# A change to a kernel

A Trainium2 kernel in raw Bass. Each change is traced through the code before it is run; then its result is given, and at the end why.

## The inputs

From the reference program:

~~~python
D_MODEL = 1024
BATCH = 1
SEQ = 256
DEPTH = 2
CHUNK = 64
Q_BLOCK = 128
N_A_LAYERS = DEPTH // 2
N_B_LAYERS = DEPTH - N_A_LAYERS
CONV_WIDTH = 31
N_HEADS = 8
QK_NOPE_DIM = 128
QK_ROPE_DIM = 64
QK_DIM = QK_NOPE_DIM + QK_ROPE_DIM
V_HEAD_DIM = 128
KV_LORA_RANK = D_MODEL // 4
Q_LORA_RANK = 3 * KV_LORA_RANK // 2
ROPE_THETA = 10000.0
SOFTMAX_SCALE = QK_DIM ** -0.5
N_GROUPS = 4
EXPERTS_PER_GROUP = 8
N_EXPERTS = N_GROUPS * EXPERTS_PER_GROUP
TOP_K_IN_GROUP = 2
D_EXPERT = D_MODEL // 2
EPS = 1e-6
MASK_VALUE = -1e30
kernel_name = "conv_mla_yoco_hier_moe_block"
_drawn_inputs = setup_inputs
def setup_inputs(seed: int = 0) -> dict:
    key = jax.random.key(seed)
    ks = iter(jax.random.split(key, 40))
    def nrm(shape, scale):
        return jax.random.normal(next(ks), shape, jnp.float32) * scale
    def gain(shape):
        return 1.0 + nrm(shape, 0.05)
    D, NA, NB, L = D_MODEL, N_A_LAYERS, N_B_LAYERS, DEPTH
    x = nrm((BATCH, SEQ, D), 1.0)
    offsets = jax.random.randint(next(ks), (BATCH, 1), 0, 64) * CHUNK
    positions = (jnp.arange(SEQ, dtype=jnp.int32)[None, :] + offsets).astype(jnp.int32)
    return {
        "x": x,
        "positions": positions,
        "a_norm_g": gain((NA, D)),
        "a_pw1_w": nrm((NA, D, 2 * D), D ** -0.5),
        "a_pw1_b": nrm((NA, 2 * D), 0.01),
        "a_dw_w": nrm((NA, CONV_WIDTH, D), CONV_WIDTH ** -0.5),
        "a_dw_b": nrm((NA, D), 0.01),
        "a_ln_g": gain((NA, D)),
        "a_ln_b": nrm((NA, D), 0.01),
        "a_pw2_w": nrm((NA, D, D), D ** -0.5),
        "a_pw2_b": nrm((NA, D), 0.01),
        "kv_norm_g": gain((D,)),
        "w_dkv": nrm((D, KV_LORA_RANK), D ** -0.5),
        "kv_latent_g": gain((KV_LORA_RANK,)),
        "w_kr": nrm((D, QK_ROPE_DIM), D ** -0.5),
        "w_ukv": nrm((KV_LORA_RANK, N_HEADS * (QK_NOPE_DIM + V_HEAD_DIM)), KV_LORA_RANK ** -0.5),
        "k_norm_g": gain((QK_DIM,)),
        "b_norm_g": gain((NB, D)),
        "w_dq": nrm((NB, D, Q_LORA_RANK), D ** -0.5),
        "q_latent_g": gain((NB, Q_LORA_RANK)),
        "w_uq": nrm((NB, Q_LORA_RANK, N_HEADS * QK_DIM), Q_LORA_RANK ** -0.5),
        "q_norm_g": gain((NB, QK_DIM)),
        "w_o": nrm((NB, N_HEADS * V_HEAD_DIM, D), (N_HEADS * V_HEAD_DIM) ** -0.5),
        "ffn_norm_g": gain((L, D)),
        "w_group": nrm((L, D, N_GROUPS), D ** -0.5),
        "b_group": nrm((L, N_GROUPS), 0.01),
        "w_router": nrm((L, D, N_EXPERTS), D ** -0.5),
        "b_router": nrm((L, N_EXPERTS), 0.01),
        "w_gate_up": nrm((L, N_EXPERTS, D, 2 * D_EXPERT), D ** -0.5),
        "w_down": nrm((L, N_EXPERTS, D_EXPERT, D), D_EXPERT ** -0.5),
    }
def setup_inputs(seed=0):
    import zlib
    import numpy as np
    out = dict(_drawn_inputs(seed))
    spreads = {}
    factors = {'a_pw1_b': 4.057,
     'a_ln_b': 4.956,
     'a_pw2_b': 2.751,
     'kv_latent_g': 2.836,
     'k_norm_g': 4.324,
     'b_norm_g': 3.982,
     'q_latent_g': 3.818,
     'q_norm_g': 3.104,
     'b_group': 3.074,
     'b_router': 3.521}
    for name, (base, spread) in spreads.items():
        noise = np.random.default_rng([zlib.crc32(name.encode()), seed]).standard_normal(out[name].shape)
        drawn = base * np.exp(spread * noise) if base else spread * noise
        out[name] = jnp.asarray(drawn.astype(out[name].dtype))
    for name, factor in factors.items():
        out[name] = (out[name] * factor).astype(out[name].dtype)
    return out
~~~

## The kernel

This version passes the check below. Parts that the changes do not touch are left out, as marked.

~~~python
from contextlib import ExitStack
import numpy as np
import concourse.bass as bass
from concourse import mybir
ALU = mybir.AluOpType
ACT = mybir.ActivationFunctionType
F32 = mybir.dt.float32
F32R = mybir.dt.float32r
I32 = mybir.dt.int32
AX_X = mybir.AxisListType.X
P = 128
EPS = 1e-6
NEG = 1e30
CAP = 64
# ... lines 15 to 17 left out
GROUPS = 4
SPLIT = 5
def trunk_kernel(nc: bass.Bass, a, out):
    _, S, D = a["x"].shape
    L, NE, _, FF2 = a["w_gate_up"].shape
    F = FF2 // 2
    TT = S // P
    KD = D // P
    KF = F // P
# ... lines 27 to 30 left out
    ROPE = a["w_kr"].shape[1]
    HR = ROPE // 2
    QK = a["k_norm_g"].shape[0]
    NOPE = QK - ROPE
# ... lines 35 to 37 left out
    NR = GROUPS + NE
    PASSES = -(-S // CAP)
    PAIRS = NE // 2
    HALF = 512
    assert TT == 2 and D == 2 * HALF and NOPE == P and DV == P and PAIR == P and KF * P == F and NE == 32
    with ExitStack() as ctx:
        def sb(name, shape, dt=F32):
            return ctx.enter_context(nc.sbuf_tensor(name, shape, dt))
        def sem(name):
            return ctx.enter_context(nc.semaphore(name))
        bank = [ctx.enter_context(nc.psum_tensor(f"bank{i}", [P, HALF], F32)) for i in range(8)]
# ... lines 49 to 64 left out
        xn = sb("xn", [P, TT, D])
        xT = sb("xT", [P, KD, S])
        NC_ = PASSES * NE + 2
        ident = sb("ident", [P, P])
        upto = sb("upto", [P, P])
        ones = sb("ones", [P, P])
# ... lines 71 to 78 left out
        wr = sb("wr", [P, L, KD, NR])
        br = sb("br", [P, L, NR])
        qk_gr = sb("qk_gr", [P, 2, ROPE])
        mask = sb("mask", [P, S])
        inv_freq = sb("inv_freq", [P, HR])
        pos_i = sb("pos_i", [P, TT], I32)
# ... lines 85 to 93 left out
        gex = sb("gex", [P, TT, GROUPS])
        gsm = sb("gsm", [P, TT])
        gw = sb("gw", [P, TT])
# ... lines 97 to 100 left out
        oh1 = sb("oh1", [P, TT, NE])
        oh2 = sb("oh2", [P, TT, NE])
# ... lines 103 to 105 left out
        w1 = sb("w1", [P, TT])
        w2 = sb("w2", [P, TT])
        picked = sb("picked", [P, TT, NE])
        slot = sb("slot", [P, TT, NC_])
        gate = sb("gate", [P, TT, NC_])
        cmx = sb("cmx", [P, 4])
        npairs_i = sb("npairs_i", [P, 1], I32)
        gate_c = sb("gate_c", [P, 1])
# ... lines 114 to 124 left out
        with ExitStack() as sparse:
            def moe_sb(name, shape, dt=F32):
                return sparse.enter_context(nc.sbuf_tensor(name, shape, dt))
            x_hi, x_lo = moe_sb("x_hi", [P, TT, D], F32R), moe_sb("x_lo", [P, TT, D], F32R)
# ... lines 129 to 132 left out
            pickT = moe_sb("pickT", [P, S], F32R)
# ... lines 134 to 138 left out
        sil = xT_flat[:, n_hid:n_hid + KF * CAP].rearrange("p (k c) -> p k c", k=KF)
# ... lines 140 to 161 left out
        pw2_b_row = view(7168, D)
# ... lines 163 to 165 left out
        krh = view(5120, TT, H, ROPE)
        qrr = view(6144, TT, H, ROPE)
# ... lines 168 to 179 left out
        cn = xn[:, 0, :]
        ckv_n = xn[:, 0, 0:TT * RKV].rearrange("p (t c) -> p t c", t=TT)
        cq_n = xn[:, 1, 0:TT * RQ].rearrange("p (t c) -> p t c", t=TT)
        kr_raw = xn[:, 0, 512:512 + TT * ROPE].rearrange("p (t c) -> p t c", t=TT)
        kr_rot = xn[:, 0, 640:640 + TT * ROPE].rearrange("p (t c) -> p t c", t=TT)
        sq_tmp = xT2[:, 0:6, :].rearrange("p a b -> p (a b)")
        rot_tmp = [view(13312 + i * 512, TT, H, HR) for i in range(4)]
# ... lines 187 to 190 left out
        for name, ap, n in (
# ... lines 192 to 195 left out
            ("k_gn", a["k_norm_g"][0:NOPE], 1), ("q_gn", a["q_norm_g"][0][0:NOPE], 1),
# ... lines 197 to 203 left out
        def over(ap, n):
            return ap.unsqueeze(2).to_broadcast([P, ap.shape[1], n])
# ... lines 206 to 209 left out
        def head_block(n):
# ... lines 211 to 213 left out
            return (dst[0:ROPE if rot else P, 4 * hg:4 * hg + 4, t * P:(t + 1) * P], rot,
# ... lines 215 to 223 left out
        x_in, w_pw1 = sem("x_in"), [sem(f"w_pw1_{i}") for i in range(KD)]
        w_pw2 = sem("w_pw2")
        rows_in, small_in, small2_in = sem("rows_in"), sem("small_in"), sem("small2_in")
        zeroed, const_ready = sem("zeroed"), sem("const_ready")
        cols_tr, cols_ready = sem("cols_tr"), sem("cols_ready")
        dve_step = sem("dve_step")
        rn_ready = sem("rn_ready")
        ssq, rms_ready, xn_ready, tr_done, xT_ready = sem("ssq"), sem("rms_ready"), sem("xn_ready"), sem("tr_done"), sem("xT_ready")
        h_ready = [sem(f"h_ready{i}") for i in range(5)]
        xT2_ready = sem("xT2_ready")
        pw1_done, sg_ready, u_ready, u_zero = sem("pw1_done"), sem("sg_ready"), sem("u_ready"), sem("u_zero")
        tap_done, diag_ready, pe_conv_done = sem("tap_done"), sem("diag_ready"), sem("pe_conv_done")
        conv_done, mean_done, diff_ready = sem("conv_done"), sem("mean_done"), sem("diff_ready")
        sq_ready, var_done, lstd_ready, dn_ready = sem("sq_ready"), sem("var_done"), sem("lstd_ready"), sem("dn_ready")
        c_ready, pw2_done, hb_ready = sem("c_ready"), sem("pw2_done"), sem("hb_ready")
# ... lines 239 to 244 stand in the diff
                "unit_in0", "unit_in1", "unit_in2", "unit_in3", "unit_in4", "unit_in5",
                "chunk_free", "hi_ready", "lo_ready", "pick_ready", "pw_ready", "g_done", "xg_ready", "xtr_done", "xhi_ready",
                "xs_ready", "u_ready", "sum_done", "silu_done", "hid_ready", "down_done", "pair_done", "y_ready",
                "back_done", "pickT_ready", "y_hi_ready", "s_done", "s_added")})
        w_c, w_uq, w_ukv, w_o = sem("w_c"), sem("w_uq"), sem("w_ukv"), sem("w_o")
        ang_ready, trig = sem("ang_ready"), sem("trig")
        c_done, csq, crms_ready, cn_ready = sem("c_done"), sem("csq"), sem("crms_ready"), sem("cn_ready")
        ctr_done, cT_ready = sem("ctr_done"), sem("cT_ready")
        kvmm_done, kv_evac, qmm_done, q_evac = sem("kvmm_done"), sem("kv_evac"), sem("qmm_done"), sem("q_evac")
        kr_ready = sem("kr_ready")
        kss_ready, krms_ready, k_ready = sem("kss_ready"), sem("krms_ready"), sem("k_ready")
        qss_ready, qrms_ready, q_ready = sem("qss_ready"), sem("qrms_ready"), sem("q_ready")
        hd_tr, hd_dve, hd_act = sem("hd_tr"), sem("hd_dve"), sem("hd_act")
        sc_done, smax_ready, exp_done, p_ready = sem("sc_done"), sem("smax_ready"), sem("exp_done"), sem("p_ready")
        ptr_done, pT_dve, pT_act = sem("ptr_done"), sem("pT_dve"), sem("pT_act")
        o_done, o_dve, o_act, wo_done = sem("o_done"), sem("o_dve"), sem("o_act"), sem("wo_done")
        out_done = sem("out_done")
        block = ctx.enter_context(nc.Block())
        @block.sync
        def _(sp):
# ... lines 265 to 267 left out
            for i in range(KD):
                c0 = (i % 2) * D + (i // 2) * 2 * P
# ... lines 270 to 276 left out
            def experts(l, first):
# ... lines 278 to 281 left out
                sp.wait_ge(npairs_ready, l + 1)
                n_pairs = sp.value_load(npairs_i[0:1, 0:1], min_val=PAIRS, max_val=PAIRS * PASSES)
                with sp.Fori(1, n_pairs) as it:
                    ex = (it % PAIRS) * 2
                    for u in range(6):
                        if u == 2:
                            sp.wait_ge(e["down_done"], it)
                        elif u == 5:
                            sp.wait_ge(e["pair_done"], it + 1)
# ... lines 291 to 293 left out
                return n_pairs
# ... lines 295 to 299 left out
            sp.dma_start(gain, a["ffn_norm_g"][0:1].to_broadcast([P, D])).then_inc(gain_in, 16)
# ... lines 301 to 303 left out
            sp.dma_start(w_dkvr_sb[:, :, RKV:RKV + ROPE], a["w_kr"].rearrange("(k p) c -> p k c", p=P)).then_inc(w_c, 16)
# ... lines 305 to 308 left out
            sp.wait_ge(E[0]["pair_done"], n0 + 1)
            sp.dma_start(w_o_sb, a["w_o"][0].rearrange("(k p) c -> p k c", p=P)).then_inc(w_o, 16)
            def first_after_attention(u):
                if u == 0:
                    sp.wait_ge(qmm_done, 6)
                    sp.wait_ge(kvmm_done, 8)
                    sp.dma_start(gain, a["ffn_norm_g"][1:2].to_broadcast([P, D])).then_inc(gain_in, 16)
# ... lines 316 to 325 left out
        def _(pool):
            nc.gpsimd.memset(ident[:, :], 0.0).then_inc(zeroed, 1)
            nc.gpsimd.memset(upto[:, :], 1.0).then_inc(zeroed, 1)
            nc.gpsimd.memset(mask[:, :], 0.0).then_inc(zeroed, 1)
# ... lines 330 to 333 left out
            nc.gpsimd.affine_select(out=upto[:, :], in_=upto[:, :], compare_op=ALU.is_ge, fill=0.0, base=0,
                                    pattern=[[1, P]], channel_multiplier=-1).then_inc(const_ready, 1)
            nc.gpsimd.memset(mask[0:CHUNK, S - CHUNK:S], -NEG).then_inc(const_ready, 1)
            nc.gpsimd.memset(ones[:, :], 1.0).then_inc(const_ready, 1)
            nc.gpsimd.memset(mean_w[:, :], 1.0 / D).then_inc(const_ready, 1)
            nc.gpsimd.memset(eps_c[:, :], EPS).then_inc(const_ready, 1)
            nc.gpsimd.memset(slot[:, :, :], -1.0).then_inc(const_ready, 1)
            nc.gpsimd.memset(gate[:, :, :], 0.0).then_inc(const_ready, 1)
            nc.gpsimd.iota(iota_i[:, :], pattern=[[1, CAP]], base=0, channel_multiplier=0).then_inc(const_ready, 1)
            for half in range(2):
                nc.gpsimd.affine_select(out=both[:, :], in_=both[:, :], compare_op=ALU.not_equal, fill=1.0, base=-half * CAP,
                                        pattern=[[-1, CAP]], channel_multiplier=1).then_inc(const_ready, 1)
                pool.wait_ge(const_ready, 10 + half)
            nc.gpsimd.memset(u_sb[:, :, 0:PAD], 0.0).then_inc(u_zero, 1)
            pool.wait_ge(small_in, 16)
            pool.wait_ge(xn_ready, 2)
            for t in range(TT):
                nc.gpsimd.tensor_tensor(h[:, t, :], h[:, t, :], pw2_b_row, ALU.add).then_inc(hb_ready, 1)
        @block.scalar
        def _(act):
# ... lines 354 to 369 stand in the diff
                        act.wait_ge(x_in, 16)
                        act.wait_ge(const_ready, 11)
                    else:
                        act.wait_ge(h_ready[i], 2 * t + 2)
                    nc.scalar.activation(xn[:, t, :], h[:, t, :], ACT.Square,
                                         accum_out=ss[:, t:t + 1]).then_inc(ssq, 1)
# ... lines 376 to 381 stand in the diff
            act.wait_ge(cols_ready, 1)
            diags = iter(range(N_PE * CW))
            for m in range(KD):
                act.wait_ge(pw1_done, m + 1)
                if m >= 2:
# ... lines 387 to 397 left out
            act.wait_ge(var_done, 1)
            nc.scalar.activation(std_t, bank[1][:, 0:S], ACT.Sqrt, bias=eps_c[:, :]).then_inc(lstd_ready, 1)
            for m in range(KD):
                act.wait_ge(dn_ready, m + 1)
                nc.scalar.activation(cv[:, m, :], cv[:, m, :], ACT.Silu, scale=col("ln_g", m), bias=col("ln_b", m)).then_inc(c_ready, 1)
# ... lines 403 to 417 stand in the diff
                            act.wait_ge(e[f"unit_in{c // 4 + c // 8}"], 16 * it + 16)
                        if c % 8 >= SPLIT:
                            act.wait_ge(e["chunk_free"], 16 * it + 8 + c - SPLIT + 1)
                        elif c % 8 < 8 - SPLIT:
                            act.wait_ge(e["chunk_free"], 16 * it + c + SPLIT + 1)
                        nc.scalar.copy(w_hi[:, c % 8 % SPLIT, :], raw[:, raw_at(c), :]).then_inc(e["hi_ready"], 1)
                def out_of(banks, dst, wait, n, done):
                    act.wait_ge(e[wait], n)
                    nc.scalar.copy(dst[:, 0:HALF], bank[banks][:, :])
                    nc.scalar.copy(dst[:, HALF:D], bank[banks + 1][:, :]).then_inc(e[done], 1)
                def gated_high(n):
                    act.wait_ge(e["pair_done"], n)
                    act.wait_ge(e["pickT_ready"], n)
                    for b in range(2):
                        ins = nc.scalar.activation(y_hi[:, b * HALF:(b + 1) * HALF], bank[2 + b][:, :], ACT.Copy, scale=gate_c[:, :])
                    ins.then_inc(e["y_hi_ready"], 1)
                def silu(n):
                    act.wait_ge(e["sum_done"], n)
                    nc.scalar.activation(sil[:, :, :], bank[0][:, 0:KF * CAP].rearrange("p (k c) -> p k c", k=KF),
                                         ACT.Silu).then_inc(e["silu_done"], 1)
                def tokens_high(n):
                    act.wait_ge(e["xtr_done"], n)
                    for b in range(2):
# ... lines 441 to 451 stand in the diff
                    high(it, 8, 10)
                    silu(2 * it + 1)
                    act.wait_ge(e["back_done"], it + 1)
                    nc.scalar.copy(gate_c[:, :], bank[1][:, S:S + 1])
                    nc.scalar.copy(pickT[:, :], bank[1][:, 0:S]).then_inc(e["pickT_ready"], 1)
                    high(it, 10, 16)
                    out_of(0, u_rows, "chunk_free", 16 * it + 24, "u_ready")
# ... lines 459 to 464 stand in the diff
            for b in range(4):
                act.wait_ge(xT_ready, 8 + b + 1)
                t, kh = b // 2, b % 2
                for j in range(4):
                    k = 4 * kh + j
# ... lines 470 to 479 left out
            for t in range(TT):
# ... lines 481 to 483 left out
                nc.scalar.activation(sc_junk(4 + t, ROPE), bank[4 + t][:, RKV:RKV + ROPE], ACT.Square, scale=rn[:, t:t + 1],
# ... lines 485 to 487 left out
            for t in range(TT):
                act.wait_ge(q_evac, 3 * t + 3)
                for hh in range(H):
                    i = t * H + hh
                    nc.scalar.activation(arena[:, 9216 + i * QK:9216 + (i + 1) * QK], q_h[:, t, hh, :], ACT.Square,
                                         accum_out=ss_h[:, 1, i:i + 1]).then_inc(qss_ready, 1)
            act.wait_ge(qss_ready, TT * H)
            nc.scalar.activation(r_h[:, 1, :], ss_h[:, 1, :], ACT.Sqrt, scale=1.0 / QK, bias=eps_c[:, :]).then_inc(qrms_ready, 1)
            act.wait_ge(kr_ready, 1)
            for t in range(TT):
                for ch in range(4):
                    act.wait_ge(kvmm_done, 4 * t + ch + 1)
                    src = bank[4 + ch][:, :].rearrange("p (h w d) -> p h w d", h=2, w=2)
                    for w in range(2):
                        i = t * H + 2 * ch + w
                        nc.scalar.activation(arena[:, 9216 + i * NOPE:9216 + (i + 1) * NOPE], src[:, w, 0, :], ACT.Square,
                                             accum_out=ss_h[:, 0, i:i + 1]).then_inc(kss_ready, 1)
                    nc.scalar.copy(k_tok[:, t, 2 * ch:2 * ch + 2, :], src[:, :, 0, :])
                    nc.scalar.copy(v_tok[:, t, 2 * ch:2 * ch + 2, :], src[:, :, 1, :]).then_inc(kv_evac, 1)
                act.wait_ge(kss_ready, (t + 1) * H)
                nc.scalar.activation(r_h[:, 0, t * H:(t + 1) * H], ss_h[:, 0, t * H:(t + 1) * H], ACT.Sqrt, scale=1.0 / QK,
                                     bias=ss_kr[:, t:t + 1]).then_inc(krms_ready, 1)
            for n in range(1, 16, 2):
                act.wait_ge(hd_tr, n + 1)
                dst, rot, g = head_block(n)
                if rot:
                    nc.scalar.copy(dst, bank[n % 8][0:ROPE, :].rearrange("p (h q) -> p h q", h=4)).then_inc(hd_act, 1)
# ... lines 515 to 517 left out
            for t in range(TT):
                act.wait_ge(smax_ready, t + 1)
                for hh in range(H):
                    sc = (sc0 if t == 0 else sc1)[:, hh, :]
                    nc.scalar.activation(sc, sc, ACT.Exp, bias=smax[:, t, hh:hh + 1],
                                         accum_out=ssum[:, t, hh:hh + 1]).then_inc(exp_done, 1)
                for n in ((1,), (3, 5))[t]:
                    act.wait_ge(ptr_done, n + 1)
                    nc.scalar.copy(prob_block(n), bank[prob_bank(n)][:, :].rearrange("p (a q) -> p a q", a=4)).then_inc(pT_act, 1)
                act.wait_ge(o_done, 2 * t + 2)
                nc.scalar.copy(oT[:, 4:8, t * P:(t + 1) * P], bank[1][:, :].rearrange("p (h q) -> p h q", h=4)).then_inc(o_act, 1)
            experts(1)
        @block.tensor
        def _(pe):
# ... lines 532 to 538 left out
            def norm(i):
                for b in range(4):
                    t, kh = b // 2, b % 2
                    if i == 0:
                        pe.wait_ge(xn_ready, t + 1)
                    else:
                        pe.wait_ge(h_ready[i], b + 1)
                    for j in range(4):
                        k = 4 * kh + j
                        ins = nc.tensor.transpose(bank[b][:, j * P:(j + 1) * P], (xn if i == 0 else h)[:, t, k * P:(k + 1) * P], ident[:, :])
# ... lines 549 to 590 left out
            def experts(l):
                e = E[l]
                norm(1 + 2 * l)
                if l == 0:
                    pe.wait_ge(small2_in, 16 * (4 * L + 4))
                pe.wait_ge(xT_ready, 4 * (2 + 2 * l))
                for t in range(TT):
                    for k in range(KD):
                        ins = nc.tensor.matmul(bank[4][:, t * CAP:t * CAP + NR], xT[:, k, t * P:(t + 1) * P], wr[:, l, k, :],
                                               start=(k == 0), stop=(k == KD - 1))
                ins.then_inc(logits_done, 1)
# ... lines 602 to 610 stand in the diff
                        for i, (t, part) in enumerate(((0, x_hi), (0, x_lo), (1, x_hi), (1, x_lo))):
                            ins = nc.tensor.matmul(bank[4 + b][:, :], pick[:, t, :], part[:, t, b * HALF:(b + 1) * HALF],
                                                   start=(i == 0), stop=(i == 3))
                    ins.then_inc(e["g_done"], 1)
                def tokens_across(n):
                    pe.wait_ge(e["xg_ready"], n)
# ... lines 617 to 620 left out
                def gate_up(it, stationary, first, last):
                    for c in range(first, last):
                        pe.wait_ge(e["lo_ready"], 16 * it + c + 1)
                        for part in (w_hi, w_lo):
                            for b in range(2):
                                ins = nc.tensor.matmul(bank[b][:, :], stationary[:, c - first, :],
                                                       part[:, c % 8 % SPLIT, b * HALF:(b + 1) * HALF],
                                                       start=(c == first and part is w_hi), stop=(c == last - 1 and part is w_lo))
                        ins.then_inc(e["chunk_free"], 1)
# ... lines 630 to 635 left out
                def add_parts(n):
                    pe.wait_ge(e["u_ready"], n)
                    for m in range(2 * KF):
                        ins = nc.tensor.matmul(bank[0][:, m * CAP:(m + 1) * CAP], u_rows[:, m * P:(m + 1) * P], both[:, :],
                                               start=True, stop=True)
                    ins.then_inc(e["sum_done"], 1)
                def scatter(j, it, added, base):
# ... lines 643 to 647 left out
                    for y in (y_hi, y_lo):
                        ins = nc.tensor.matmul(bank[6 + j % 2][:, :], pickT[:, t * P:(t + 1) * P],
                                               y[:, hf * HALF:(hf + 1) * HALF], start=(y is y_hi), stop=(y is y_lo))
                    ins.then_inc(e["s_done"], 1)
                def way_back(n):
# ... lines 653 to 655 left out
                    for t in range(TT):
                        ins = nc.tensor.matmul(bank[1][:, S:S + 1], pw[:, t, :], ones[:, 0:1], start=(t == 0), stop=(t == TT - 1))
# ... lines 658 to 661 left out
                pe.wait_ge(npairs_ready, l + 1)
                n_pairs = pe.value_load(npairs_i[0:1, 0:1], min_val=PAIRS, max_val=PAIRS * PASSES)
                with pe.Fori(0, n_pairs) as it:
# ... lines 665 to 675 left out
                    pe.wait_ge(e["pickT_ready"], it + 2)
# ... lines 677 to 682 left out
                    down(1, e["pair_done"])
# ... lines 684 to 788 left out
        def _(dve):
            dve_n = [0]
            V = nc.vector
            def link(ins):
                dve_n[0] += 1
                ins.then_inc(dve_step, 1)
                dve.wait_ge(dve_step, dve_n[0])
# ... lines 796 to 802 left out
            def across(i, g):
                for b in range(4):
                    t, kh = b // 2, b % 2
                    dve.wait_ge(tr_done, 4 * i + b + 1)
                    V.tensor_tensor(xT[:, 4 * kh:4 * kh + 4, t * P:(t + 1) * P], bank[b][:, :].rearrange("p (k q) -> p k q", k=4),
                                    over(col(g, 4 * kh, 4), P), ALU.mult).then_inc(xT_ready, 1)
            def inverse_rms(i):
                dve.wait_ge(rms_ready, i + 1)
                V.reciprocal(rn[:, :], rms[:, 0:2]).then_inc(rn_ready, 1)
            inverse_rms(0)
            dve.wait_ge(rn_ready, 1)
            for t in range(TT):
                V.tensor_scalar(xn[:, t, :], h[:, t, :], rn[:, t:t + 1], None, ALU.mult).then_inc(xn_ready, 1)
# ... lines 816 to 818 left out
            p1 = float(np.float32(np.floor(TWO_PI * 2 ** 8) / 2 ** 8))
            p2 = float(np.floor((TWO_PI - p1) * 2 ** 20) / 2 ** 20)
            p3 = float(np.float32(TWO_PI - p1 - p2))
            dve.wait_ge(small2_in, 16 * (4 * L + 4))
            link(V.tensor_copy(pos_f[:, :], pos_i[:, :]))
            for t in range(TT):
                ins = V.tensor_scalar(ang[:, t, :], inv_freq[:, :], pos_f[:, t:t + 1], None, ALU.mult)
            link(ins)
            link(V.tensor_scalar(ang_k[:, :, :], ang[:, :, :], 1.0 / TWO_PI, None, ALU.mult))
            link(V.tensor_scalar(ang_k[:, :, :], ang_k[:, :, :], MAGIC, None, ALU.add))
            link(V.tensor_scalar(ang_k[:, :, :], ang_k[:, :, :], -MAGIC, None, ALU.add))
            for part in (p1, p2):
                link(V.scalar_tensor_tensor(out=ang[:, :, :], in0=ang_k[:, :, :], scalar=-part, in1=ang[:, :, :],
                                            op0=ALU.mult, op1=ALU.add))
            link(V.scalar_tensor_tensor(out=ang[:, :, :], in0=ang_k[:, :, :], scalar=-p3, in1=ang[:, :, :],
                                        op0=ALU.mult, op1=ALU.add))
            PI_IN = float(np.nextafter(np.float32(np.pi), np.float32(0)))
            V.tensor_scalar(ang[:, :, :], ang[:, :, :], PI_IN, -PI_IN, ALU.min, ALU.max).then_inc(ang_ready, 1)
            dve.wait_ge(u_zero, 1)
            def glu(m):
                dve.wait_ge(sg_ready, m + 1)
                V.scalar_tensor_tensor(out=u_sb[:, m, PAD:PAD + S], in0=bank[4 + m % 4][:, 0:S], scalar=col("pw1_b", m),
                                       in1=sg[:, m % 2, :], op0=ALU.add, op1=ALU.mult).then_inc(u_ready, 1)
            taps, last_tap = 0, {}
            for m0 in range(0, KD - N_PE, 2):
# ... lines 844 to 847 left out
                for w in range(CW):
# ... lines 849 to 851 left out
                    for m in (m0, m0 + 1):
                        if w == 0:
                            ins = V.tensor_scalar(cv[:, m, :], u_sb[:, m, 0:S], dwT[:, m, 0:1], col("dw_b", m), ALU.mult, ALU.add)
                        else:
                            dve.wait_ge(tap_done, last_tap[m])
                            ins = V.scalar_tensor_tensor(out=cv[:, m, :], in0=u_sb[:, m, w:w + S], scalar=dwT[:, m, w:w + 1],
                                                         in1=cv[:, m, :], op0=ALU.mult, op1=ALU.add)
# ... lines 859 to 864 left out
            for i in range(N_PE):
                m = KD - N_PE + i
                dve.wait_ge(pe_conv_done, i + 1)
                V.tensor_scalar(cv[:, m, :], bank[2 + i][:, 0:S], col("dw_b", m), None, ALU.add).then_inc(conv_done, 1)
# ... lines 869 to 873 left out
            link(V.reciprocal(rstd_t, std_t))
# ... lines 875 to 877 left out
            for j in range(4):
                t, hf = j // 2, j % 2
                dve.wait_ge(pw2_done, j + 1)
                V.tensor_tensor(h[:, t, hf * HALF:(hf + 1) * HALF], bank[4 + j][:, :], h[:, t, hf * HALF:(hf + 1) * HALF],
                                ALU.add).then_inc(h_ready[1], 1)
            def experts(l):
                e = E[l]
                across(1 + 2 * l, f"ffn_norm_g{l}")
                inverse_rms(1 + 2 * l)
                dve.wait_ge(rn_ready, 2 + 2 * l)
                dve.wait_ge(gain_in, 16 * (l + 1))
                for t in range(TT):
                    V.scalar_tensor_tensor(out=xn[:, t, :], in0=h[:, t, :], scalar=rn[:, t:t + 1], in1=gain,
                                           op0=ALU.mult, op1=ALU.mult).then_inc(xn_ready, 1)
# ... lines 892 to 897 stand in the diff
                    ins = V.scalar_tensor_tensor(out=lg[:, t, :], in0=bank[4][:, t * CAP:t * CAP + NR], scalar=rn[:, t:t + 1],
                                                 in1=br[:, l, :], op0=ALU.mult, op1=ALU.add)
                link(ins)
                link(V.tensor_reduce(gmx[:, :], lg[:, :, 0:G], AX_X, ALU.max))
                V.tensor_tensor(gex[:, :, :], lg[:, :, 0:G], over(gmx[:, :], G), ALU.subtract).then_inc(gexp_in, 1)
                link(V.tensor_tensor(geq[:, :, :], lg[:, :, 0:G], over(gmx[:, :], G), ALU.is_equal))
                link(V.tensor_tensor(geq[:, :, :], geq[:, :, :], iota_m[:, 0:G].unsqueeze(1).to_broadcast([P, TT, G]), ALU.mult))
                link(V.tensor_reduce(gix[:, :], geq[:, :, :], AX_X, ALU.min))
                link(V.tensor_tensor(geq[:, :, :], iota_m[:, 0:G].unsqueeze(1).to_broadcast([P, TT, G]), over(gix[:, :], G), ALU.is_equal))
                link(V.tensor_scalar(geq[:, :, :], geq[:, :, :], NEG, -NEG, ALU.mult, ALU.add))
                link(V.tensor_tensor(em[:, :, :].rearrange("p t (g x) -> p t g x", g=G),
                                     lg[:, :, G:NR].rearrange("p t (g x) -> p t g x", g=G),
                                     geq[:, :, :].unsqueeze(3).to_broadcast([P, TT, G, EG]), ALU.add))
                im = iota_m[:, 0:NE].unsqueeze(1).to_broadcast([P, TT, NE])
                for mx, oh in ((mx1, oh1), (mx2, oh2)):
                    link(V.tensor_reduce(mx[:, :], em[:, :, :], AX_X, ALU.max))
                    link(V.tensor_tensor(eeq[:, :, :], em[:, :, :], over(mx[:, :], NE), ALU.is_equal))
                    link(V.tensor_tensor(eeq[:, :, :], eeq[:, :, :], im, ALU.mult))
                    link(V.tensor_reduce(eix[:, :], eeq[:, :, :], AX_X, ALU.min))
                    link(V.tensor_tensor(oh[:, :, :], im, over(eix[:, :], NE), ALU.is_equal))
                    if mx is mx1:
                        link(V.scalar_tensor_tensor(out=em[:, :, :], in0=oh[:, :, :], scalar=-2 * NEG, in1=em[:, :, :],
# ... lines 920 to 948 stand in the diff
                        V.tensor_tensor(w_lo[:, c % 8 % SPLIT, :], raw[:, raw_at(c), :], w_hi[:, c % 8 % SPLIT, :],
                                        ALU.subtract).then_inc(e["lo_ready"], 1)
                def one_hot(n):
                    for s in range(2):
                        for t in range(TT):
                            ins = V.tensor_scalar(pick[:, t, s * CAP:(s + 1) * CAP], iota[:, :],
                                                  slot[:, t, bass.ds(2 * n + s, 1)], None, ALU.is_equal)
                    ins.then_inc(e["pick_ready"], 1)
                def gated(n):
                    for s in range(2):
                        for t in range(TT):
                            ins = V.tensor_scalar(pw[:, t, s * CAP:(s + 1) * CAP], iota[:, :],
                                                  slot[:, t, bass.ds(2 * n + s, 1)], gate[:, t, bass.ds(2 * n + s, 1)],
                                                  ALU.is_equal, ALU.mult)
                    ins.then_inc(e["pw_ready"], 1)
                def tokens_low(n):
                    dve.wait_ge(e["xhi_ready"], n)
                    for b in range(2):
                        ins = V.tensor_tensor(xs[:, :, 4 * b:4 * b + 4, CAP:PAIR].rearrange("p s k c -> p k s c"),
                                              bank[4 + b][:, :].rearrange("p (k s c) -> p k s c", k=4, s=2),
                                              xs[:, :, 4 * b:4 * b + 4, 0:CAP].rearrange("p s k c -> p k s c"), ALU.subtract)
                    ins.then_inc(e["xs_ready"], 1)
                def hidden(n, s):
                    dve.wait_ge(e["silu_done"], n)
                    V.tensor_tensor(hid[:, s, :, s * CAP:(s + 1) * CAP], sil[:, :, :],
                                    bank[0][:, KF * CAP:2 * KF * CAP].rearrange("p (k c) -> p k c", k=KF),
                                    ALU.mult).then_inc(e["hid_ready"], 1)
                def gated_low(n):
                    dve.wait_ge(e["y_hi_ready"], n)
                    for b in range(2):
                        ins = V.scalar_tensor_tensor(out=y_lo[:, b * HALF:(b + 1) * HALF], in0=bank[2 + b][:, :], scalar=gate_c[:, :],
                                                     in1=y_hi[:, b * HALF:(b + 1) * HALF], op0=ALU.mult, op1=ALU.subtract)
                    ins.then_inc(e["y_ready"], 1)
                def add_scattered(j, it, added):
                    t, hf = j // 2, j % 2
# ... lines 984 to 1004 stand in the diff
                    add_scattered(0, it, e["s_added"])
                    add_scattered(1, it, e["s_added"])
                    low(it, 8, 9)
                    hidden(2 * it + 1, 0)
                    add_scattered(2, it, e["s_added"])
                    add_scattered(3, it, e["s_added"])
                    low(it, 9, 13)
                    dve.wait_ge(e["back_done"], it + 1)
                    one_hot(it + 1)
# ... lines 1014 to 1019 stand in the diff
            experts(0)
            across(2, "b_norm_g")
            inverse_rms(2)
            dve.wait_ge(trig, 2)
            link(V.tensor_tensor(cos[:, :, :], cos[:, :, :], cos[:, :, :], ALU.mult))
            link(V.tensor_scalar(cos[:, :, :], cos[:, :, :], -2.0, 1.0, ALU.mult, ALU.add))
            dve.wait_ge(crms_ready, 1)
            link(V.reciprocal(rr[:, 2:4], rms[:, 2:4]))
# ... lines 1028 to 1030 left out
            def latents(dst, b, g, w, n):
                dve.wait_ge(ctr_done, n)
                V.tensor_tensor(dst, bank[b][:, 0:w * S].rearrange("p (k q) -> p k q", k=w), over(g, S), ALU.mult).then_inc(cT_ready, 1)
# ... lines 1034 to 1036 left out
            link(V.reciprocal(rr[:, 0:2], rms[:, 0:2]))
            for t in range(TT):
                V.tensor_scalar(kr_raw[:, t, :], bank[4 + t][:, RKV:RKV + ROPE], rn[:, t:t + 1], None, ALU.mult)
                V.tensor_scalar(ckv_n[:, t, :], bank[4 + t][:, 0:RKV], rn[:, t:t + 1], rr[:, t:t + 1], ALU.mult,
                                ALU.mult).then_inc(cn_ready, 1)
            V.tensor_scalar(ss_kr[:, :], ss_kr[:, :], 1.0 / QK, EPS, ALU.mult, ALU.add).then_inc(kr_ready, 1)
            def rotate(dst, src, shape, tmp):
                def like(x):
                    return x if len(shape) == 3 else x.unsqueeze(2).to_broadcast([P, TT, H, HR])
                lo, hi = (slice(0, HR), slice(HR, ROPE))
# ... lines 1047 to 1054 left out
                link(V.tensor_tensor(pick_(dst, hi), tmp[2], tmp[3], ALU.add))
# ... lines 1056 to 1062 left out
            link(V.tensor_tensor(kr_raw, kr_raw, qk_gr[:, 0, :].unsqueeze(1).to_broadcast([P, TT, ROPE]), ALU.mult))
            rotate(kr_rot, kr_raw, (P, TT, HR), [t[:, :, 0, :] for t in rot_tmp])
# ... lines 1065 to 1069 left out
            link(V.reciprocal(r_h[:, 1, :], r_h[:, 1, :]))
            q_all = q_tok.rearrange("p t (h c) -> p (t h) c", h=H)
            link(V.tensor_tensor(q_all, q_all, over(r_h[:, 1, :], QK), ALU.mult))
            q_r = q_h[:, :, :, NOPE:QK]
            link(V.tensor_tensor(q_r, q_r, qk_gr[:, 1, :].unsqueeze(1).unsqueeze(1).to_broadcast([P, TT, H, ROPE]), ALU.mult))
            rotate(qrr, q_r, (P, TT, H, HR), rot_tmq)
            V.memset(cmx[:, 0:1], 0.0).then_inc(q_ready, 1)
            for t in range(TT):
# ... lines 1078 to 1080 left out
                link(V.reciprocal(rk, rk))
                V.tensor_tensor(k_tok[:, t, :, :], k_tok[:, t, :, :], over(rk, NOPE), ALU.mult)
                ins = V.tensor_tensor(krh[:, t, :, :], kr_rot[:, t, :].unsqueeze(1).to_broadcast([P, H, ROPE]), over(rk, ROPE), ALU.mult)
            ins.then_inc(k_ready, 1)
            for n in range(0, 16, 2):
                dve.wait_ge(hd_tr, n + 1)
                dst, rot, g = head_block(n)
                if rot:
                    V.tensor_copy(dst, bank[n % 8][0:ROPE, :].rearrange("p (h q) -> p h q", h=4)).then_inc(hd_dve, 1)
                else:
                    V.tensor_scalar(dst, bank[n % 8][:, :].rearrange("p (h q) -> p h q", h=4), g, None, ALU.mult).then_inc(hd_dve, 1)
            scale = float(QK) ** -0.5
# ... lines 1093 to 1103 left out
            def probs(t):
# ... lines 1105 to 1107 left out
                V.tensor_tensor(sc, sc, over(sinv[:, t, :], (t + 1) * P), ALU.mult).then_inc(p_ready, 1)
# ... lines 1109 to 1114 left out
            def add_attention(t):
                for hf in range(2):
                    dve.wait_ge(wo_done, 2 * t + hf + 1)
                    V.tensor_tensor(h[:, t, hf * HALF:(hf + 1) * HALF], bank[wo_bank(2 * t + hf)][:, :],
                                    h[:, t, hf * HALF:(hf + 1) * HALF], ALU.add).then_inc(h_ready[3], 1)
# ... lines 1120 to 1159 left out
~~~

## The check

Each version is built for the chip and then run in the instruction-level simulator with its race detector on. The run must end, and the outputs must be finite and agree with the reference within bounds. A version can fail by a data race, a semaphore race, a deadlock, NaN or inf, wrong values, a read of memory that it has not written, or a refusal by the build. The simulator fills memory that was never written with NaN and refuses most reads of bytes that still belong to an earlier tile. The race detector takes semaphore waits and drains, with what follows from them, as order. Queue order serves between TensorE's matmuls and transposes, except in the row-tile case below; on another engine it does not order a compute instruction's write after an earlier compute instruction's read, whatever the distance. It also counts as data races, when nothing orders them, two engines on one PSUM bank and 32-partition quadrant, reads included; two matmuls from different row tiles of one tiling mode into one bank and quadrant; and two Pool instructions in which different Q7 cores both read or both write the same 16 partitions, the cores being counted from each operand's start partition. A wait on an engine's compute instruction covers its earlier compute instructions. Most reads of SBUF or PSUM bytes last written under another tensor's name are refused, padding included.

## Change 1, to the kernel above

~~~diff
--- before.py
+++ after.py
@@ -239,6 +239,7 @@
         gain_in, xh_ready, xsplit_ready, logits_done = sem("gain_in"), sem("xh_ready"), sem("xsplit_ready"), sem("logits_done")
         gexp_in, gexp_ready, eexp_in, eexp_ready = sem("gexp_in"), sem("gexp_ready"), sem("eexp_in"), sem("eexp_ready")
         mask_ready, pos_done, npairs_ready = sem("mask_ready"), sem("pos_done"), sem("npairs_ready")
+        count_done = sem("count_done")
         E = []
         for l in range(L):
             E.append({n: sem(f"{n}_{l}") for n in (
@@ -354,16 +355,6 @@
             for r, n, ap in row_loads:
                 act.dma_start(rows[r:r + n, :], ap).then_inc(rows_in, 16)
             act.dma_start(dw_rows[0:CW, :], a["a_dw_w"][0]).then_inc(rows_in, 16)
-            act.dma_start(pw2_b_row, a["a_pw2_b"].to_broadcast([P, D])).then_inc(small_in, 16)
-            for l in range(L):
-                act.dma_start(wr[:, l, :, 0:GROUPS], a["w_group"][l].rearrange("(k p) g -> p k g", p=P)).then_inc(small2_in, 16)
-                act.dma_start(wr[:, l, :, GROUPS:NR], a["w_router"][l].rearrange("(k p) g -> p k g", p=P)).then_inc(small2_in, 16)
-                act.dma_start(br[:, l, 0:GROUPS], a["b_group"][l:l + 1].to_broadcast([P, GROUPS])).then_inc(small2_in, 16)
-                act.dma_start(br[:, l, GROUPS:NR], a["b_router"][l:l + 1].to_broadcast([P, NE])).then_inc(small2_in, 16)
-            act.dma_start(qk_gr[:, 0, :], a["k_norm_g"][NOPE:QK].unsqueeze(0).to_broadcast([P, ROPE])).then_inc(small2_in, 16)
-            act.dma_start(qk_gr[:, 1, :], a["q_norm_g"][0:1, NOPE:QK].to_broadcast([P, ROPE])).then_inc(small2_in, 16)
-            act.dma_start(inv_freq[:, :], a["inv_freq"].to_broadcast([P, HR])).then_inc(small2_in, 16)
-            act.dma_start(pos_i[:, :], a["positions"][0].rearrange("(t p) -> p t", p=P), allow_slow_non_contiguous=True).then_inc(small2_in, 16)
             def norm(i):
                 for t in range(TT):
                     if i == 0:
@@ -376,6 +367,16 @@
                 act.wait_ge(ssq, 2 * i + 2)
                 nc.scalar.activation(rms[:, 0:2], ss[:, 0:2], ACT.Sqrt, scale=1.0 / D, bias=eps_c[:, :]).then_inc(rms_ready, 1)
             norm(0)
+            act.dma_start(pw2_b_row, a["a_pw2_b"].to_broadcast([P, D])).then_inc(small_in, 16)
+            for l in range(L):
+                act.dma_start(wr[:, l, :, 0:GROUPS], a["w_group"][l].rearrange("(k p) g -> p k g", p=P)).then_inc(small2_in, 16)
+                act.dma_start(wr[:, l, :, GROUPS:NR], a["w_router"][l].rearrange("(k p) g -> p k g", p=P)).then_inc(small2_in, 16)
+                act.dma_start(br[:, l, 0:GROUPS], a["b_group"][l:l + 1].to_broadcast([P, GROUPS])).then_inc(small2_in, 16)
+                act.dma_start(br[:, l, GROUPS:NR], a["b_router"][l:l + 1].to_broadcast([P, NE])).then_inc(small2_in, 16)
+            act.dma_start(qk_gr[:, 0, :], a["k_norm_g"][NOPE:QK].unsqueeze(0).to_broadcast([P, ROPE])).then_inc(small2_in, 16)
+            act.dma_start(qk_gr[:, 1, :], a["q_norm_g"][0:1, NOPE:QK].to_broadcast([P, ROPE])).then_inc(small2_in, 16)
+            act.dma_start(inv_freq[:, :], a["inv_freq"].to_broadcast([P, HR])).then_inc(small2_in, 16)
+            act.dma_start(pos_i[:, :], a["positions"][0].rearrange("(t p) -> p t", p=P), allow_slow_non_contiguous=True).then_inc(small2_in, 16)
             act.wait_ge(ang_ready, 1)
             nc.scalar.activation(sin[:, :, :], ang[:, :, :], ACT.Sin).then_inc(trig, 1)
             nc.scalar.activation(cos[:, :, :], ang[:, :, :], ACT.Sin, scale=0.5).then_inc(trig, 1)
@@ -403,15 +404,6 @@
             def experts(l):
                 e = E[l]
                 norm(1 + 2 * l)
-                for t in range(TT):
-                    act.wait_ge(xn_ready, 2 * (1 + l) + t + 1)
-                    nc.scalar.copy(x_hi[:, t, :], xn[:, t, :]).then_inc(xh_ready, 1)
-                act.wait_ge(gexp_in, l + 1)
-                nc.scalar.activation(gex[:, :, :], gex[:, :, :], ACT.Exp).then_inc(gexp_ready, 1)
-                act.wait_ge(eexp_in, l + 1)
-                nc.scalar.activation(w2[:, :], w2[:, :], ACT.Exp).then_inc(eexp_ready, 1)
-                act.wait_ge(npairs_ready, l + 1)
-                n_pairs = act.value_load(npairs_i[0:1, 0:1], min_val=PAIRS, max_val=PAIRS * PASSES)
                 def high(it, first, last):
                     for c in range(first, last):
                         if c % 4 == 0:
@@ -441,11 +433,21 @@
                         ins = nc.scalar.copy(xs[:, :, 4 * b:4 * b + 4, 0:CAP].rearrange("p s k c -> p k s c"),
                                              bank[4 + b][:, :].rearrange("p (k s c) -> p k s c", k=4, s=2))
                     ins.then_inc(e["xhi_ready"], 1)
+                for t in range(TT):
+                    act.wait_ge(xn_ready, 2 * (1 + l) + t + 1)
+                    nc.scalar.copy(x_hi[:, t, :], xn[:, t, :]).then_inc(xh_ready, 1)
+                act.wait_ge(gexp_in, l + 1)
+                nc.scalar.activation(gex[:, :, :], gex[:, :, :], ACT.Exp).then_inc(gexp_ready, 1)
+                high(0, 0, SPLIT - 1)
+                act.wait_ge(eexp_in, l + 1)
+                nc.scalar.activation(w2[:, :], w2[:, :], ACT.Exp).then_inc(eexp_ready, 1)
+                high(0, SPLIT - 1, SPLIT)
                 out_of(4, xg, "g_done", 1, "xg_ready")
                 tokens_high(1)
                 nc.scalar.activation(warm[:, :], eps_c[:, :], ACT.Silu)
-                with act.Fori(0, n_pairs) as it:
-                    high(it, 0, SPLIT)
+                act.wait_ge(npairs_ready, l + 1)
+                n_pairs = act.value_load(npairs_i[0:1, 0:1], min_val=PAIRS, max_val=PAIRS * PASSES)
+                def pair(it):
                     gated_high(it + 1)
                     high(it, SPLIT, 8)
                     out_of(0, u_rows, "chunk_free", 16 * it + 16, "u_ready")
@@ -459,6 +461,10 @@
                     out_of(4, xg, "g_done", it + 2, "xg_ready")
                     silu(2 * it + 2)
                     tokens_high(it + 2)
+                pair(0)
+                with act.Fori(1, n_pairs) as it:
+                    high(it, 0, SPLIT)
+                    pair(it)
                 gated_high(n_pairs + 1)
             experts(0)
             norm(2)
@@ -602,9 +608,9 @@
                 pe.wait_ge(mask_ready, l + 1)
                 nc.tensor.matmul(bank[5][:, 0:NE], upto[:, :], picked[:, 0, :], start=True, stop=True)
                 nc.tensor.matmul(bank[5][:, NE:2 * NE], ones[:, :], picked[:, 0, :], start=True, stop=False)
-                nc.tensor.matmul(bank[5][:, NE:2 * NE], upto[:, :], picked[:, 1, :], start=False, stop=True)
-                nc.tensor.matmul(bank[5][:, 2 * NE:3 * NE], ones[:, :], picked[:, 0, :], start=True, stop=False)
-                nc.tensor.matmul(bank[5][:, 2 * NE:3 * NE], ones[:, :], picked[:, 1, :], start=False, stop=True).then_inc(pos_done, 1)
+                nc.tensor.matmul(bank[5][:, NE:2 * NE], upto[:, :], picked[:, 1, :], start=False, stop=True).then_inc(pos_done, 1)
+                nc.tensor.matmul(bank[6][:, 0:NE], ones[:, :], picked[:, 0, :], start=True, stop=False)
+                nc.tensor.matmul(bank[6][:, 0:NE], ones[:, :], picked[:, 1, :], start=False, stop=True).then_inc(count_done, 1)
                 def gather(n):
                     pe.wait_ge(e["pick_ready"], n)
                     for b in range(2):
@@ -892,6 +898,11 @@
                 for t in range(TT):
                     dve.wait_ge(xh_ready, 2 * l + t + 1)
                     V.tensor_tensor(x_lo[:, t, :], xn[:, t, :], x_hi[:, t, :], ALU.subtract).then_inc(xsplit_ready, 1)
+                V.memset(gate_c[:, :], 0.0)
+                V.tensor_scalar(pickT[:, :], mask[:, :], 0.0, None, ALU.mult).then_inc(e["pickT_ready"], 1)
+                V.memset(bank[2][:, :], 0.0)
+                V.memset(bank[3][:, :], 0.0).then_inc(e["pair_done"], 1)
+                V.memset(cmx[:, 0:1], 0.0).then_inc(e["chunk_free"], 8)
                 G = GROUPS
                 dve.wait_ge(logits_done, l + 1)
                 for t in range(TT):
@@ -920,29 +931,11 @@
                                                     op0=ALU.mult, op1=ALU.add))
                 V.tensor_tensor(picked[:, :, :], oh1[:, :, :], oh2[:, :, :], ALU.add).then_inc(mask_ready, 1)
                 V.tensor_tensor(w2[:, :], mx2[:, :], mx1[:, :], ALU.subtract).then_inc(eexp_in, 1)
-                dve.wait_ge(gexp_ready, l + 1)
-                link(V.tensor_reduce(gsm[:, :], gex[:, :, :], AX_X, ALU.add))
-                link(V.reciprocal(gw[:, :], gsm[:, :]))
-                dve.wait_ge(eexp_ready, l + 1)
-                link(V.tensor_scalar(w1[:, :], w2[:, :], 1.0, None, ALU.add))
-                link(V.reciprocal(w1[:, :], w1[:, :]))
-                link(V.tensor_tensor(w1[:, :], w1[:, :], gw[:, :], ALU.mult))
-                link(V.tensor_tensor(w2[:, :], w1[:, :], w2[:, :], ALU.mult))
-                link(V.tensor_tensor(oh1[:, :, :], oh1[:, :, :], over(w1[:, :], NE), ALU.mult))
-                link(V.tensor_tensor(oh2[:, :, :], oh2[:, :, :], over(w2[:, :], NE), ALU.mult))
-                link(V.tensor_tensor(oh1[:, :, :], oh1[:, :, :], oh2[:, :, :], ALU.add))
-                for q in range(PASSES):
-                    V.tensor_copy(gate[:, :, q * NE:(q + 1) * NE], oh1[:, :, :])
                 dve.wait_ge(pos_done, l + 1)
                 link(V.tensor_tensor(eeq[:, :, :], bank[5][:, 0:TT * NE].rearrange("p (t x) -> p t x", t=TT), picked[:, :, :], ALU.mult))
                 for q in range(PASSES):
                     ins = V.tensor_scalar(slot[:, :, q * NE:(q + 1) * NE], eeq[:, :, :], -1.0 - q * CAP, None, ALU.add)
                 link(ins)
-                link(V.tensor_reduce(cmx[:, 0:1], bank[5][:, 2 * NE:3 * NE], AX_X, ALU.max))
-                for q in range(1, PASSES):
-                    link(V.tensor_scalar(cmx[:, q:q + 1], cmx[:, 0:1], q * CAP + 0.5, float(PAIRS), ALU.is_ge, ALU.mult))
-                link(V.tensor_reduce(cmx[:, 0:1], cmx[:, 1:PASSES], AX_X, ALU.add))
-                V.tensor_scalar(npairs_i[:, :], cmx[:, 0:1], float(PAIRS), None, ALU.add).then_inc(npairs_ready, 1)
                 def low(it, first, last):
                     for c in range(first, last):
                         dve.wait_ge(e["hi_ready"], 16 * it + c + 1)
@@ -984,21 +977,34 @@
                     dve.wait_ge(e["s_done"], 4 * it + 1 + j)
                     V.tensor_tensor(h[:, t, hf * HALF:(hf + 1) * HALF], bank[6 + j % 2][:, :],
                                     h[:, t, hf * HALF:(hf + 1) * HALF], ALU.add).then_inc(added, 1)
-                dve.wait_ge(dve_step, dve_n[0])
                 one_hot(0)
-                dve.wait_ge(logits_done, l + 1)
-                V.memset(gate_c[:, :], 0.0)
-                V.tensor_scalar(pickT[:, :], mask[:, :], 0.0, None, ALU.mult).then_inc(e["pickT_ready"], 1)
-                V.memset(bank[2][:, :], 0.0)
-                V.memset(bank[3][:, :], 0.0).then_inc(e["pair_done"], 1)
+                dve.wait_ge(count_done, l + 1)
+                link(V.tensor_reduce(cmx[:, 0:1], bank[6][:, 0:NE], AX_X, ALU.max))
+                for q in range(1, PASSES):
+                    link(V.tensor_scalar(cmx[:, q:q + 1], cmx[:, 0:1], q * CAP + 0.5, float(PAIRS), ALU.is_ge, ALU.mult))
+                link(V.tensor_reduce(cmx[:, 0:1], cmx[:, 1:PASSES], AX_X, ALU.add))
+                V.tensor_scalar(npairs_i[:, :], cmx[:, 0:1], float(PAIRS), None, ALU.add).then_inc(npairs_ready, 1)
+                low(0, 0, SPLIT)
+                tokens_low(1)
+                dve.wait_ge(gexp_ready, l + 1)
+                link(V.tensor_reduce(gsm[:, :], gex[:, :, :], AX_X, ALU.add))
+                link(V.reciprocal(gw[:, :], gsm[:, :]))
+                dve.wait_ge(eexp_ready, l + 1)
+                link(V.tensor_scalar(w1[:, :], w2[:, :], 1.0, None, ALU.add))
+                link(V.reciprocal(w1[:, :], w1[:, :]))
+                link(V.tensor_tensor(w1[:, :], w1[:, :], gw[:, :], ALU.mult))
+                link(V.tensor_tensor(w2[:, :], w1[:, :], w2[:, :], ALU.mult))
+                link(V.tensor_tensor(oh1[:, :, :], oh1[:, :, :], over(w1[:, :], NE), ALU.mult))
+                link(V.tensor_tensor(oh2[:, :, :], oh2[:, :, :], over(w2[:, :], NE), ALU.mult))
+                link(V.tensor_tensor(oh1[:, :, :], oh1[:, :, :], oh2[:, :, :], ALU.add))
+                for q in range(PASSES):
+                    ins = V.tensor_copy(gate[:, :, q * NE:(q + 1) * NE], oh1[:, :, :])
+                link(ins)
                 for s in range(2):
                     V.memset(hid[:, s, :, (1 - s) * CAP:(2 - s) * CAP], 0.0)
-                V.memset(sil[:, 0, 0:1], 0.0).then_inc(e["chunk_free"], 8)
                 dve.wait_ge(npairs_ready, l + 1)
                 n_pairs = dve.value_load(npairs_i[0:1, 0:1], min_val=PAIRS, max_val=PAIRS * PASSES)
-                tokens_low(1)
-                with dve.Fori(0, n_pairs) as it:
-                    low(it, 0, SPLIT)
+                def pair(it):
                     gated_low(it + 1)
                     low(it, SPLIT, 8)
                     gated(it)
@@ -1014,6 +1020,10 @@
                     low(it, 13, 16)
                     hidden(2 * it + 2, 1)
                     tokens_low(it + 2)
+                pair(0)
+                with dve.Fori(1, n_pairs) as it:
+                    low(it, 0, SPLIT)
+                    pair(it)
                 gated_low(n_pairs + 1)
                 for j in range(4):
                     add_scattered(j, n_pairs, h_ready[2 + 2 * l])
~~~

### Trace

1. Hunks in order.
 - Semaphore `count_done` is added.
 - The ACT loads (`pw2_b_row`, `wr`, `br`, `qk_gr`, `inv_freq`, `pos_i`) move behind `norm(0)`.
 - ACT `experts`: the x_hi copies and both Exps move below the helpers. `high(0,0,4)` and `high(0,4,5)` are hoisted, the `npairs_ready` wait moves later, and pair 0 is peeled.
 - PE: the counts move from bank 5 columns 64:96 to bank 6 columns 0:32, with `count_done`.
 - DVE: the memsets of `gate_c`, `pickT`, banks 2 and 3 and the `chunk_free` +8 move ahead of `logits_done`. The gate arithmetic moves behind `tokens_low(1)`. The `sil` memset becomes one on `cmx`. `low(0,0,5)` is hoisted and pair 0 is peeled.

2. Moved loads: can a cycle form? `norm(0)` waits for `x_in` and `const_ready` 11, and Pool reaches 11 before its `small_in` wait. DVE waits `small2_in` at 16*(4L+4) = 192. The loads number 4*2+4 = 12, giving 192, and all are issued before ACT's `act.wait_ge(ang_ready, 1)`. DVE's `inverse_rms(0)` needs only `rms_ready`. No cycle. First reads of these buffers still sit behind `small_in` or `small2_in`.

3. Bank 5 and bank 6 on PE. Bank 5 keeps two groups: columns 0:32 closed, then 32:64 with start followed by an accumulate. A start clears the bank's bits and not its data, so columns 0:32 survive. Bank 6 has start, then accumulate, over the same columns; the sum is right. DVE reads bank 5 after `pos_done` while PE may still write bank 6: different banks, so no conflict.

4. Who used bank 6 before? In layer 0 DVE's pw2 adds read it and raise `h_ready[1]`, which PE waits for in `norm`. In layer 1 the additions raise `h_ready[3]`, also waited for. Who writes it next? `scatter` writes `bank[6 + j % 2]` inside PE's Fori, after `npairs_ready`, which DVE raises after its linked reduce of `bank[6][:, 0:NE]`. Ordered on both sides. `gather(1)` into banks 4 and 5 waits `pick_ready`, which covers the linked read of bank 5 and the reads of the logits in bank 4.

5. Early memset of banks 2 and 3. DVE's own `across` read these banks, and DVE queue order does not order a write after a read. `inverse_rms` then increments `rn_ready`, and DVE waits `rn_ready` at 2+2l; that wait covers the earlier reads. PE's transposes into these banks are covered by `tr_done`. PE's next work is logits in bank 4, so nothing competes; the later `down` is inside the loop. Closed.

6. Early `pickT` and `gate_c`. In layer 1, could layer 0 still read them? ACT's last `gated_high` gives `y_hi_ready`, awaited by `gated_low`; PE's last scatters give `s_done`, awaited by `add_scattered`. The zero source `mask` is written by Pool under `const_ready`, and ACT waited for 11 before `rms_ready`, which DVE awaited. Any aliases of `pickT` would be in lines left out, but conv and attention reads of PE end before `pw2_done` or `wo_done`, which precede this point.

7. The `chunk_free` +8. It now rides on a memset of `cmx[:, 0:1]`. The next write of `cmx` is the linked reduce, many links later, so write order holds. ACT's `high(0,...)` waits 6, 7, 8 for c = 0, 1, 2, and none for c = 3, 4. Could PE's increments meet 6? PE's first needs `lo_ready` 1, thus `hi_ready` 1, thus ACT past the wait for 6. DVE alone supplies these.

8. ACT's early `high`. Does w_hi land on bytes still read? It follows `gexp_in`, raised by DVE after `logits_done` and after `x_lo`. PE is past its xT reads, and DVE's remaining routing buffers are separate `sb` tensors. c = 0 needs `unit_in0` at 16 and c = 4 needs `unit_in1` at 16; SP's first issues are in left-out lines. The visible SP Fori starts at 1, so pair 0's loads are issued outside it.

9. Order of waits for the prologue.
 - DVE: memsets, `logits_done`, `gexp_in`, routing, `mask_ready`, `eexp_in`, `pos_done`, `one_hot(0)`, `count_done`, `npairs_ready`, `low(0,0,5)`, `tokens_low(1)`.
 - ACT: `gexp_in`, c 0..3, `eexp_in`, c 4, `g_done` 1, `xtr_done` 1.
 - DVE's `low` needs `hi_ready` 1..5, all given before ACT awaits `g_done`. `g_done` needs `pick_ready`, given before `low`. `tokens_low(1)` needs `xhi_ready` from ACT. ACT never needs `lo_ready` here. No cycle.

10. Removed waits. `dve.wait_ge(dve_step, dve_n[0])` repeated what `link(ins)` on the slots already does, so `one_hot(0)` sees its slots. `gexp_ready` and `eexp_ready` still precede the reads of `gex` and `w2`. The overwrite of `oh1` follows the `picked` read across several links. `gate` now ends in `link(ins)`, before `gated(0)`.

11. The removed `sil` memset: ACT's `silu` writes all of `sil` after `sum_done`, before `hidden` reads it. `hid` halves are zeroed after `logits_done` and before the first `hidden`, whose `hid_ready` covers the memset. As hid appears to share xT's bytes, that position matters: PE's xT reads are over.

12. Peeling. Old trips 0..n-1 each did `high(it,0,5)` and the rest; new code does trip 0 inline and 1..n-1 in Fori. Trip 1: c = 0 waits `chunk_free` 16+6 = 22. PE's 16 bring `chunk_free` to 8 + 16 = 24 at the end of trip 0, and 22 comes after 14 chunks. Chunk 13 (slot 13 % 8 % 5 = 0) is the last in slot 0, so 22 is exact. The middle trip is the same by offset 16. The last trip ends with `gated_high(n_pairs + 1)` unchanged. n is at least 16, so Fori(1, n) runs. DVE's trip 0 uses `gated(0)` with `bass.ds(0, 1)`, the form `one_hot(0)` already takes.

13. `npairs_i` is written before ACT, PE, SP and DVE load it, each behind `npairs_ready`. In layer 1 all engines' layer-0 loads precede results DVE has awaited. Semaphores: about 155 by the visible names.

14. Weighing. The riskiest new access is the memset of banks 2 and 3 before `logits_done`; the `rn_ready` wait closes it. The next is ACT's early w_hi writes, closed by `gexp_in`. The residue is the left-out SP issue order and aliases. The forecast is a pass.

Verdict before the run: it passes the check (chance of passing: 84 in 100).

### Result

The version passed the check.

## Why change 1 passed

A near version failed with a data race:

~~~text
RaceCondition: Single-core race (core 0)
READ(gate) without proper synchronization with prior op WRITE(gate) which is DVE instruction #307, but this READ is only synchronized with DVE instructions through #306.
Prior Instruction I-2842 : DVE TensorCopy wait:S[dve_step]>=45 out=[dt.float32@gate_set:[[260, 128], [130, 2], [1, 32]]] in=[dt.float32@oh1_set:[[64, 128], [1, 64]]] 
[cut]
~~~

From that version to this one:

~~~diff
--- before.py
+++ after.py
@@ -999,6 +999,6 @@
                 link(V.tensor_tensor(oh1[:, :, :], oh1[:, :, :], oh2[:, :, :], ALU.add))
                 for q in range(PASSES):
-                    V.tensor_copy(gate[:, :, q * NE:(q + 1) * NE], oh1[:, :, :])
-                dve.wait_ge(dve_step, dve_n[0])
+                    ins = V.tensor_copy(gate[:, :, q * NE:(q + 1) * NE], oh1[:, :, :])
+                link(ins)
                 for s in range(2):
                     V.memset(hid[:, s, :, (1 - s) * CAP:(2 - s) * CAP], 0.0)
~~~

The easiest place to break was `gate`. The old code had the same bare copies into `gate[:, :, q * NE:(q + 1) * NE]`, but the linked `eeq` and `slot` operations came after them, and a wait on a later instruction covers earlier ones. The change moves the copies behind `tokens_low(1)`, after those links. `ins = V.tensor_copy(...)` with `link(ins)` replaces that cover: the last copy increments `dve_step`, and Vector waits for it.

The near version used `dve.wait_ge(dve_step, dve_n[0])`. The copies raised nothing, so `dve_n[0]` still counted the `oh1` link, and the wait repeated one already met. The message fits: `WRITE(gate)` is #307, the read is ordered only through #306. Its reader is cut off; likely it is `gated(0)`. The waits before that reader (`y_hi_ready`, `hi_ready` for chunks 5 to 7) trace back to Vector work before the copies.

The deciding rule is the checker's: queue order alone does not order these accesses. The Trainium skill's VectorE page agrees that a same-engine read after a write needs a semaphore, yet it measured one intervening Vector operation removing the stale read. Several intervene here, so harm on the chip in the near version is unclear (not run).

The trace in hindsight. The forecast was right. Step 10 decided it: "`gate` now ends in `link(ins)`, before `gated(0)`". It did not name the lost cover of the old `eeq` and `slot` links, and step 14 ranked other accesses as riskier.

Recounted: 12 loads give 192; the `chunk_free` waits are 6, 7, 8, then 22 in trip 1; the printed semaphores come to 153.

Steps 6 (aliases of `pickT`), 8 (first unit loads, routing buffers) and 11 (`hid` on the bytes of `xT`) rested on left-out lines. The pass settles those doubts for the simulator only.

To carry over. When unlinked Vector writes are moved past the linked operations that used to follow them, check that their own last instruction or a later Vector compute instruction increments the semaphore awaited before the read, or that a drain stands between. Waiting again on an unchanged count such as `dve_n[0]` covers nothing new.
